# Two-layer trunk with pooling, latent attention and delta-rule branches

A Trainium2 kernel in Tile, and a series of changes to it. Each change is traced through the code, then its result is given.

The kernel runs a two-layer trunk over 256 prompt tokens and 64 sample tokens, with a pooling branch, a latent-attention branch and a delta-rule branch merged through gates. Each weight tile that `load_w` fills is split by `split_w` into `wh` and `wl`, and `mm3` multiplies the parts on TensorE into PSUM tiles that `ps` takes by tag. In the attention part a loop over `bb` gathers pages of cached keys by indirect DMA, forms scores in `sc` over nine values of `k`, and takes the softmax exponentials before `attend` and `combine`. Eight prompt heads are interleaved into that loop by `prompt_scores` and `prompt_attend`, and spare gate products fill further room. Tile derives the semaphores and gives out slots by tag, while `tc.manual_schedule` keeps the instructions of TensorE inside the loop in code order.

## The inputs

The reference program's inputs, by name, type and shape:

~~~text
x_prompt: float32 [1, 256, 1024]
x_sample: float32 [8, 8, 1024]
cache_kv_latent: float32 [2, 160, 128, 256]
cache_k_rope: float32 [2, 160, 128, 32]
state_pool: float32 [2, 8, 15, 512]
state_conv: float32 [2, 8, 3, 1536]
state_delta: float32 [2, 8, 8, 64, 64]
page_table: int32 [8, 16]
norm_g: float32 [2, 1024]
w_in: float32 [2, 1024, 7344]
pool_mix: float32 [2, 4, 128, 128]
pool_scale: float32 [2, 512]
q_norm_g: float32 [2, 384]
w_uq: float32 [2, 384, 768]
kv_norm_g: float32 [2, 256]
w_uk: float32 [2, 256, 8, 64]
w_uv: float32 [2, 256, 8, 64]
conv_w: float32 [2, 4, 1536]
a_log: float32 [2, 8]
dt_bias: float32 [2, 8]
dn_norm_g: float32 [2, 64]
w_br_pool: float32 [2, 512, 1024]
w_br_mla: float32 [2, 512, 1024]
w_br_dn: float32 [2, 512, 1024]
w_out: float32 [2, 1024, 1024]
final_norm_g: float32 [1024]
~~~

## The kernel

This version passes the check below. Parts that the changes do not touch are left out, as marked.

~~~python
import math
from contextlib import ExitStack, contextmanager
import numpy as np
import concourse.bass as bass
import concourse.bacc as _bacc
import concourse.tile as _tile
from concourse import mybir
from concourse.bass_utils import run_bass_kernel_spmd as _run
F32 = mybir.dt.float32
F32R = mybir.dt.float32r
I32 = mybir.dt.int32
AF = mybir.ActivationFunctionType
ALU = mybir.AluOpType
AX = mybir.AxisListType
PSUM = bass.MemoryType.PSUM
DM, TP, TS, T = 1024, 256, 64, 320
NB, NS, NPAGE, PAGE = 8, 8, 16, 128
EPS = 1e-6
SCALE = 96 ** -0.5
NEG = -1e30
WINDOWS = (2, 4, 8, 16)
C_POOL, C_ZPOOL, C_Q, C_KV, C_KR, C_ZMLA = 0, 512, 1024, 1408, 1664, 1696
C_QKV, C_ZDN, C_BETA, C_ALPHA, C_GATE = 2208, 3744, 4256, 4264, 4272
WRAW = 4
RQ = 1
FT, FU, FN = 3, 1, 2
KVB = 8
WSP = 2
THB = 2
NG = 12
ORD0 = (4, 5)
PRM, RNB, STB, XT, WLP = "M", "M", "M", ("A", "B"), 2
WARM, WN, TA = 8, 6, 1
XK, XL, XD = 2, 2, (0, 2, 4)
KS = [{'kk': [1, 1, 2, 3], 'ga': 3, 'gm': [0, 2, 0], 'un': 16, 'gb': 0, 'gc': [0, 0, 0], 'ft': [5, 2, 3, 3, 2], 'fu': [0, 1, 2, 1], 'fn': 3, 'gs': [0, 0, 2, 1, 0], 'gq': 0, 'gp': [0, 0, 0, 0, 0, 1, 1, 0], 'ge': [1, 1, 1], 'ya': 'B', 'zb': 'A', 'fy': [2, 1, 1], 'fz': [1, 1, 1], 'p1': [2, 2, 2, 2], 'p2': [2, 2, 2, 2], 'hd': [3, 0, 2, 1, 1, 1, 0, 0], 'fo': [0, 1, 2, 3, 4, 5, 6, 7, 8, 9, 12, 13, 10, 14, 11, 18, 15, 16, 17, 19], 'to': [0, 2, 6, 1, 3, 5, 7, 13, 14, 8, 15, 16, 18, 9, 17, 10, 4, 11, 12], 'bt': ['A', 'A', 'A', 'A', 'M'], 'lo': [1, 2, 4, 5, 8, 13], 'zp': [-1, -1, -1, 19, -1, -1, -1, -1], 'f8': 3}, {'kk': [1, 1, 2, 3], 'ga': 3, 'gm': [0, 0, 0], 'un': 8, 'gb': 1, 'gc': [0, 0, 0], 'ft': [5, 2, 3, 3, 1], 'fu': [0, 1, 2, 1], 'fn': 3, 'gs': [0, 0, 2, 1, 0], 'gq': 0, 'gp': [0, 0, 0, 0, 0, 1, 1, 0], 'ge': [1, 1, 2], 'ya': 'B', 'zb': 'B', 'fy': [2, 1, 2], 'fz': [1, 0, 1], 'p1': [2, 2, 3, 1], 'p2': [2, 2, 2, 2], 'hd': [3, 0, 2, 1, 1, 1, 0, 0], 'fo': [0, 1, 5, 2, 3, 4, 6, 7, 8, 9, 12, 13, 10, 14, 11, 18, 15, 16, 17, 19], 'to': [0, 2, 5, 1, 6, 3, 7, 13, 14, 8, 15, 16, 18, 9, 17, 10, 4, 11, 12], 'bt': ['A', 'A', 'A', 'M', 'M'], 'lo': [1, 2, 4, 5, 15], 'zp': [-1, -1, -1, 19, -1, -1, -1, -1], 'f8': 3}]
LEVELS = (8, 16, 32)
HD = (2, 1, 1, 1, 1, 1, 1, 0)
def _constants():
    cols, at = [], {}
    def add(name, a):
        full = np.zeros((128, a.shape[1]), np.float32)
        full[: a.shape[0]] = a
        at[name] = (sum(c.shape[1] for c in cols), a.shape[1])
        cols.append(full)
    p = np.arange(128)
    eye = np.eye(128, dtype=np.float32)
    add("ident", eye)
    add("bones", (p[:, None] // 64 == p[None, :] // 64).astype(np.float32))
    add("ones", np.ones((128, 128), np.float32))
    add("sel2", eye[:, :64] + eye[:, 64:])
    diag = np.where(p[None, :] <= p[:, None], 0.0, NEG).astype(np.float32)
    add("causal", np.concatenate([diag, np.zeros((128, 128), np.float32), diag], axis=1))
    s = p % 8
    win = np.full((128, 112), NEG, np.float32)
    for half in range(2):
        r = slice(64 * half, 64 * half + 64)
        win[r, 48 + 8 * half : 56 + 8 * half] = np.where(np.arange(8)[None, :] <= s[r, None], 0.0, NEG)
    add("win", win)
    add("bm", (np.arange(128)[:, None] % 64 // 8 == np.arange(8)[None, :]).astype(np.float32))
    add("okv", np.stack([p % 8 * 4 + a for a in range(4)], axis=1).astype(np.float32))
    add("okr", (p % 8).astype(np.float32)[:, None])
    j, i = p[:, None] % 64, np.arange(64)[None, :]
    rst = np.ones((128, T), np.float32)
    rst[:, :TP:64] = 0.0
    rst[:, TP::8] = 0.0
    add("rst", rst)
    delt = np.zeros((128, 512), np.float32)
    tsel = np.zeros((128, 32), np.float32)
    for h in range(8):
        pr, e = divmod(h, 2)
        delt[64 + h, pr * 64 : pr * 64 + 64] = 1.0
        delt[64 + h, 256 + e * 64 : 320 + e * 64] = 1.0
        delt[32 + h, pr * 128 + e * 64 : pr * 128 + e * 64 + 64] = 1.0
        for n, row in enumerate((0, 32, 64, 96)):
            tsel[row + h, 16 * e + 4 * n + pr] = 1.0
    add("tsel", tsel)
    add("delt", delt)
    add("mask_p", np.where(i >= j, 0.0, NEG).astype(np.float32))
    add("mask_s", np.where((i >= j) & (i // 8 == j // 8), 0.0, NEG).astype(np.float32))
    for m in LEVELS:
        add(f"lvl{m}", ((i // (2 * m) == j // (2 * m)) & (j % (2 * m) < m) & (i % (2 * m) >= m)).astype(np.float32))
    add("up8", ((i > j) & (i // 8 == j // 8)).astype(np.float32))
    add("bd8", (i // 8 == j // 8).astype(np.float32))
    add("eye8", (np.arange(8)[None] == p[:, None] % 8).astype(np.float32))
    add("invcnt", np.tile(np.concatenate([1.0 / np.minimum(np.arange(16) + 1, w) for w in WINDOWS])[None].astype(np.float32), (128, 1)))
    half = 16
    inv = np.power(np.float32(10000.0), -np.arange(half, dtype=np.float32) / np.float32(half)).astype(np.float32)
    pos = np.concatenate([np.arange(TP), np.tile(2048 + np.arange(NS), NB)]).astype(np.float32)
    ang = (pos[:, None] * inv[None, :]).astype(np.float32)
    cos, sin = np.cos(ang).astype(np.float32).T, np.sin(ang).astype(np.float32).T
    add("cos", np.tile(np.concatenate([cos, cos]), (4, 1)))
    add("sin", np.tile(np.concatenate([-sin, sin]), (4, 1)))
    r, tok = p[:, None], np.arange(64)[None, :]
    add("smp", np.concatenate([(r == tok // 16 * 32 + 16 * k + tok % 16) & (tok // 8 % 2 == b) for k in range(2) for b in range(2)], axis=1).astype(np.float32))
    return np.concatenate(cols, axis=1), at
CONST, CAT = _constants()
C_P1, C_ROPE = CAT["rst"][0], CAT["cos"][0]
def trunk(tc, I, O, layers=2):
    nc = tc.nc
    ctx = ExitStack()
    mult, add, sub, amax, amin = ALU.mult, ALU.add, ALU.subtract, ALU.max, ALU.min
    pool = lambda name, **k: ctx.enter_context(tc.tile_pool(name=name, bufs=1, **k))
    per = pool("per")
    banks, wcfg = {}, {}
    @contextmanager
    def phase(name, psum, side="left"):
        with tc.tile_pool(name=name, bufs=1, side=side, reuse_waits="tile") as sb, tc.tile_pool(name=name + "_ps", bufs=1, space=PSUM, reuse_waits="tile") as pp:
# ... lines 108 to 116 left out
    def ps(tag, name):
        return banks["pool"].tile([128, 512], F32, tag=tag, name=name, bufs=banks["n"][tag])
    def enter(*a, **k):
        st = ExitStack()
        return st, st.enter_context(phase(*a, **k))
    cst = per.tile([128, C_P1], F32, name="cst")
    parts = [cst, None, None]
    nc.scalar.dma_start(cst[:, :384], I["consts"][:, :384])
    def c(n):
        k, w = CAT[n]
        i = (k >= C_P1) + (k >= C_ROPE)
        k -= (0, C_P1, C_ROPE)[i]
        return parts[i][:, k : k + w]
    ident, ones, bones, sel2 = c("ident"), c("ones"), c("bones"), c("sel2")
    epsc = per.tile([128, 5], F32, name="epsc")
# ... lines 132 to 137 left out
    def bc(ap, shape):
        return ap.to_broadcast(shape)
# ... lines 140 to 142 left out
    def load_w(src, nk, n):
        raw = per.tile([128, 8, 128], F32, tag="wraw", name="wraw", bufs=WRAW)
        nc.sync.dma_start(raw[:, :nk, :n], src.rearrange("(k p) n -> p k n", p=128))
        return raw
    turn, hold = [0], []
    def split_w(raw, nk, view=None, spare=False):
        turn[0] += 1
        wp, n = (wcfg["pool"], wcfg["n"]) if wcfg and turn[0] % 2 else (per, WSP)
        wh = wp.tile([128, 8, 128], F32R, tag="wh", name="wh", bufs=n)
        wl = wp.tile([128, 8, 128], F32R, tag="wl", name="wl", bufs=n)
        h, lo = wh[:, :nk, :], wl[:, :nk, :]
        if view:
            h, lo = view(h), view(lo)
        i = hold.pop(0) if hold else None
        with tc.issue_after(i.ins) if i else ExitStack():
            act(h, raw, AF.Copy)
        (nc.gpsimd.tensor_tensor if spare or turn[0] in K["lo"] else tt)(lo, raw, h.bitcast(F32), sub)
        return wh, wl
    def split_x(h, lo, x, scale=None):
        if scale is None:
            i = act(h, x, AF.Copy)
            tt(lo, x, h.bitcast(F32), sub)
        else:
            i = act(h, x, AF.Copy, scale=scale)
            stt(lo, x, scale, h.bitcast(F32), mult, sub)
        return i
    def mm3(out, w, x, nk, first=0):
        wh, wl = w
        xh, xl = x
        if l == 0 and turn[0] <= WLP:
            for k in range(nk):
                nc.tensor.matmul(out, wh[:, k, :], xh[:, first + k, :], start=k == 0, stop=False)
                nc.tensor.matmul(out, wh[:, k, :], xl[:, first + k, :], start=False, stop=False)
            for k in range(nk):
                nc.tensor.matmul(out, wl[:, k, :], xh[:, first + k, :], start=False, stop=k == nk - 1)
            return
        for k in range(nk):
            nc.tensor.matmul(out, wh[:, k, :], xh[:, first + k, :], start=k == 0, stop=False)
            nc.tensor.matmul(out, wh[:, k, :], xl[:, first + k, :], start=False, stop=False)
            nc.tensor.matmul(out, wl[:, k, :], xh[:, first + k, :], start=False, stop=k == nk - 1)
    def open1(l):
        pec, ptc = ExitStack(), ExitStack()
        pe = pec.enter_context(tc.tile_pool(name=f"pe_{l}", bufs=1, side="right", reuse_waits="tile"))
        p1c, p1 = enter(f"p1_{l}", dict(zip(("pj", "A", "B", "M"), K["p1"])))
        pt = ptc.enter_context(tc.tile_pool(name=f"pt_{l}", bufs=1, reuse_waits="tile"))
        return pec, pe, p1c, p1, ptc, pt
    K = KS[0]
    opened = open1(0)
    _, _, _, p1, _, pt = opened
    zero = pt.tile([128, 455], F32, tag="V", name="zero", bufs=2)[:, :256]
    nc.vector.memset(zero, 0.0)
# ... lines 194 to 197 left out
    for t, src in enumerate((I["x_prompt"][0, :128], I["x_prompt"][0, 128:], I["x_sample"].rearrange("b s d -> (b s) d"))):
        n = src.shape[0]
        x = pt.tile([128, DM], F32, tag="TS", name="x", bufs=3)[:n]
        nc.sync.dma_start(x, src)
        xnat.append((x, n))
    g8 = pt.tile([8, 128], F32, name="g8")
    nc.scalar.dma_start(g8, I["norm_g"][0].rearrange("(k p) -> k p", p=128))
    ahead = []
    def thin(l):
        raw = per.tile([128, 8, 128], F32, tag="wraw", name="wraw", bufs=WRAW)[:, :, :72]
        nc.gpsimd.memset(raw[:, :, 40:64], 0.0)
        with nc.allow_non_contiguous_dma(reason="thin columns"):
            for col, n, at in ((C_KR, 32, 0), (C_BETA, 8, 32), (C_ALPHA, 8, 64)):
                nc.sync.dma_start(raw[:, :, at : at + n], I["w_in"][l][:, col : col + n].rearrange("(k p) n -> p k n", p=128))
        return raw
    def load_conv(l):
        old = [pt.tile([128, 2, 4, 64], F32, tag="AT", name="old", bufs=3).rearrange("p c q i -> p (c q i)") for _ in range(3)]
        conv_old = I["state_conv"][l].rearrange("b j c -> (b j) c")
        for i in range(3):
            nc.sync.dma_start(old[i][:24, :], conv_old[:, i * 512 : i * 512 + 512])
        return old
# ... lines 219 to 226 left out
    def load_prm(l, nat, qs, after=None):
        r, k = 0, 0
        def rows(src, n, c0=0, step=True):
            nonlocal r, k
            qs[k % len(qs)].dma_start(nat[r : r + n, c0 : c0 + src.shape[1]], src)
            k += 1
            r += n if step else 0
# ... lines 234 to 243 left out
        pr = per.tile([128, 80], F32, name=f"prm{l}")
# ... lines 245 to 248 left out
        ad = per.tile([128, 2], F32, name=f"adt{l}")
# ... lines 250 to 255 left out
    class Norm:
        def __init__(self, pool):
            self.acc = pool.tile([128, T], F32, name="sqa")
            self.warm = pool.tile([128, 1], F32, name="warmn")
            self.pool, self.k = pool, 0
        def add(self, x):
            self.last = self.acc if self.k == 0 else self.pool.tile([128, T], F32, tag="sqx", name="sqx", bufs=2)
            if self.k == WN:
                with tc.issue_after(self.square.ins):
                    act(self.warm, zero_b if last else one_b, AF.Sqrt if last else AF.Ln)
            self.square = act(self.last, x, AF.Square, **(dict(bias=self.warm) if self.k == 7 and WN < 8 else {}))
            if 0 < self.k < 7:
                nc.gpsimd.tensor_tensor(self.acc, self.acc, self.last, add)
            self.k += 1
    def norm_end(nm):
        b = ps("pj", "ss")
        nc.tensor.matmul(b[:, :T], ones, nm.acc, start=True, stop=False)
        nc.tensor.matmul(b[:, :T], ones, nm.last, start=False, stop=True)
        act(rn, b[:, :T], AF.Ln, scale=1.0 / DM, bias=eps_b)
        act(rn, rn, AF.Exp, scale=-0.5)
    rn = per.tile([128, T], F32, name="rn")
    xn = (per.tile([128, 8, T], F32R, name="xnH"), per.tile([128, 8, T], F32R, name="xnL"))
    pin = tc.keep_in_program_order
    r3 = pt.tile([128, 3], F32, name="r3")
    act(r3, bc(one_b, [128, 3]), AF.Ln)
    for t, (x, n) in enumerate(xnat):
        sq = pt.tile([128, 4 * T], F32, tag="l2", name="sq", bufs=2)[:, :DM]
# ... lines 283 to 288 left out
    g0 = pt.tile([128, 8], F32, name="g0")
    pin(act(g0, b[:, :8], AF.Copy))
    xT = p1.tile([128, 8, T], F32, tag="kv5", name="xT", bufs=1)
    tags = [t for t in XT for _ in range(banks["n"][t])]
    bx = []
    def copy_x(k):
        if k in XD:
            nc.vector.tensor_copy(xT[:, k, :], bx[k][:, :T])
        else:
            act(xT[:, k, :], bx[k][:, :T], AF.Copy)
# ... lines 299 to 313 left out
    load_prm(0, pt.tile([128, 512], F32, tag="c6", name="nat", bufs=1)[:80, :128], (nc.gpsimd, nc.scalar), exp)
    b = ps(RNB, "rn")
    for t, (x, n) in enumerate(xnat):
        dg = pt.tile([128, 128], F32, tag="dg", name="dg", bufs=3)
# ... lines 318 to 322 left out
    def rstd(pq, tiles, dim, tag):
        b = ps("M", "ss")
        for k, x in enumerate(tiles):
            sq = pq.tile([128, T], F32, tag="sq", name="sq", bufs=2)
# ... lines 327 to 332 left out
        r = pq.tile([128, T], F32, tag="rs", name="rs", bufs=1)
# ... lines 334 to 336 left out
    for l in range(layers):
        turn[0], K = 0, KS[l]
        P = prm[l]
        g_norm, g_ps, g_q, g_kv = P[:, 0:8], P[:, 8:12], P[:, 12:15], P[:, 15:17]
        g_conv, g_dn, g_fin = P[:, 17:65], P[:, 65:66], P[:, 66:74]
        pec, pe, p1c, p1, ptc, pt = opened if l == 0 else open1(l)
        hkv = pe.tile([128, 2, T], F32, name="hkv")
        chunk = {}
        def proj(col):
            w = split_w(ahead.pop(0) if ahead else load_w(I["w_in"][l][:, col : col + 128], 8, 128), 8)
            b = ps(chunk.get("tag", "pj"), "pj")
            mm3(b[:, :T], w, xn, 8)
            return b[:, :T]
        zs = [None] * 12
        def zproj(i, col):
            b = proj(col)
            z = per.tile([128, T], F32, tag="zs", name="zs", bufs=12)
            tt(z, b, rn, mult)
            t = per.tile([128, T], F32, tag="th", name="th", bufs=THB)
            act(t, z, AF.Tanh, scale=0.5)
            stt(z, t, 1.0, z, add, mult)
            zs[i] = z
# ... lines 359 to 361 left out
        def gate(tag, spare=False):
            n, m = order.pop(0)
            c0 = C_GATE + branches[n][0] * DM + m * 128
            w = split_w(load_w(I["w_in"][l][:, c0 : c0 + 128], 8, 128), 8, spare=spare)
            b = ps(tag, "gate")
            mm3(b[:, :T], w, xn, 8)
            t = per.tile([128, T], F32, tag="gt", name="gt", bufs=NG)
            tt(t, b[:, :T], rn, mult)
            act(t, t, AF.Tanh, scale=0.5)
            early[n, m] = t
        rn_s = rn[:, TP:].rearrange("p (b i) -> p b i", i=8)
        stT = pt.tile([128, 12, 24], F32, name="stT")
        b = ps(STB, "stT")
        old = old0 if l == 0 else load_conv(l)
        spn = pt.tile([128, 8, 64], F32, tag="ATm", name="spn", bufs=3).rearrange("p a b -> p (a b)")[:120]
# ... lines 377 to 380 left out
        cnew = pt.tile([128, 12, 32], F32, name="cnew")
        mixw = pt.tile([128, 4, 128], F32, name="mixw")
        nc.scalar.dma_start(mixw, I["pool_mix"][l].rearrange("g c d -> c g d"))
        spT = pt.tile([128, 480], F32, name="spT")
# ... lines 385 to 388 left out
        def conv(ct):
            b = proj(C_QKV + ct * 128)
            V = pt.tile([128, 455], F32, tag="V", name="V", bufs=2)[:, :347]
# ... lines 392 to 398 left out
            y = pt.tile([128, 455], F32, tag="cy", name="cy", bufs=2)[:, :344]
# ... lines 400 to 403 left out
            t = pt.tile([128, 344], F32, tag="ct", name="ct", bufs=2)
            act(t, y, AF.Tanh, scale=0.5)
            return y, t
        def conv_out(out, y, t):
            stt(out[:, :TP], t[:, :TP], 1.0, y[:, :TP], add, mult)
            f = lambda a: a[:, 259:].rearrange("p (b i) -> p b i", i=11) if a.shape[1] == 347 else None
            ys = bass.AP(y.tensor, y[:, 259:].offset, [y.ap[0], [11, 8], [1, 8]])
            ts = bass.AP(t.tensor, t[:, 259:].offset, [t.ap[0], [11, 8], [1, 8]])
            stt(out[:, TP:].rearrange("p (b i) -> p b i", i=8), ts, 1.0, ys, add, mult)
# ... lines 413 to 416 left out
        tts = [(t, 2 * t, 2 if t < 2 else 1) for t in range(3)]
        def bt(ck, n, k):
            return bc(tok[:, ck : ck + n, 4 * k : 4 * k + 4].unsqueeze(3), [128, n, 4, 64])
        qk = [pt.tile([128, 4, T], F32, name="kk"), p1.tile([128, 4, T], F32, name="qq")]
        l2, done = {}, {}
        def unit(a, p):
            if p == 0:
                l2[a] = pt.tile([128, 4 * T], F32, tag="l2", name="l2", bufs=2).rearrange("p (q n) -> p q n", q=4)
            o = qk[a][:, p, :]
            conv_out(o, *conv(4 - 4 * a + p))
            sq = pt.tile([128, T], F32, tag="sq", name="sq", bufs=2)
# ... lines 428 to 431 left out
        def unit_norm(a, after=None):
            with tc.issue_after(after.ins) if after else ExitStack():
                act(l2[a], l2[a], AF.Ln, scale=0.25, bias=eps_b)
            act(l2[a], l2[a], AF.Exp, scale=-0.5, bias=lnk_b)
            for p in range(4):
                done[a] = tt(qk[a][:, p, :], qk[a][:, p, :], l2[a][:, p, :], mult)
# ... lines 438 to 440 left out
        parts[1] = pt.tile([128, C_ROPE - C_P1], F32, name="cst1")
# ... lines 442 to 447 left out
        kr4 = per.tile([128, T], F32, name="kr4", tag="kr4")
        tt(kr4[0:32, :], bs[0:32, :T], rn[0:32, :], mult)
        SM = pt.tile([128, T], F32, name="SM")
        EG = pt.tile([128, 12], F32, name="EG")
# ... lines 452 to 457 left out
        al = pt.tile([128, 455], F32, tag="cy", name="al", bufs=2)[:, :T]
        t1 = pt.tile([128, 455], F32, tag="cy", name="t1", bufs=2)[:, :T]
# ... lines 460 to 482 left out
        tok = p1.tile([128, 5, 16], F32, name="tok")
# ... lines 484 to 490 left out
        el4 = p1.tile([128, 4, 12], F32, name="el")
# ... lines 492 to 495 left out
        pout = pt.tile([128, 512], F32, name="pout")
        vT = [None] * 4
        def value(p):
            vT[p] = pt.tile([128, T], F32, tag="co", name="co", bufs=4)
            conv_out(vT[p], *conv(8 + p))
        def pooling(g):
            win = WINDOWS[g]
            b = proj(C_POOL + 128 * g)
            U = pt.tile([128, 455], F32, tag="V", name="U", bufs=2)
# ... lines 505 to 509 left out
            u = pt.tile([128, 128], F32, tag="u", name="u", bufs=2)
# ... lines 511 to 515 left out
            while step < win:
                nx = pt.tile([128, 455], F32, tag="cy", name="us", bufs=2)
# ... lines 518 to 520 left out
            d = pt.tile([128, 344], F32, tag="ct", name="d", bufs=2)[:, :T]
# ... lines 522 to 528 left out
            zs[g] = per.tile([128, T], F32, tag="zs", name="zs", bufs=12)
            act(zs[g], b[:, :T], AF.Copy, scale=g_ps[:, g : g + 1])
        def pool_gate(g):
            b = proj(C_ZPOOL + 128 * g)
            z = per.tile([128, T], F32, tag="f", name="z", bufs=2)
            tt(z, b, rn, mult)
            t = per.tile([128, T], F32, tag="th", name="th", bufs=THB)
# ... lines 536 to 538 left out
        def pool_out():
            nc.gpsimd.dma_start(O["p_pool"][l, 0], pout[49:64, :])
            nc.sync.dma_start(O["s_pool"][l][:, 0:7, :], I["state_pool"][l][:, 8:15, :])
            for bb in range(NB):
                nc.gpsimd.dma_start(O["s_pool"][l, bb, 7:15, :], pout[64 + 8 * bb : 72 + 8 * bb, :])
        def tables():
            load_prm(1, pt.tile([128, 512], F32, tag="c6", name="nat", bufs=1)[:80, :128], (nc.sync,))
            ptab = per.tile([128, NB], I32, name="ptab")
# ... lines 547 to 550 left out
            for ll in range(layers):
                off = per.tile([128, 5], F32, name=f"off{ll}")
                nc.vector.tensor_scalar(off[:, 0:4], c("okv"), float(ll * n_pool * 32), None, add)
                nc.vector.tensor_scalar(off[:, 4:5], c("okr"), float(ll * n_pool * 8), None, add)
                ix = per.tile([128, 4, NB], I32, name=f"idx{ll}")
                for a in range(4):
                    nc.vector.tensor_scalar(ix[:, a, :], ptab, 32.0, off[:, a : a + 1], mult, add)
                ir = per.tile([128, NB], I32, name=f"idr{ll}")
# ... lines 559 to 565 left out
        def late_tables():
            with tc.issue_after(done[0].ins) if TA else ExitStack():
                tables()
# ... lines 569 to 579 left out
        def fill(n=1, tag="pj"):
            chunk["tag"] = tag
            for _ in range(n):
                if fillers:
                    fillers.pop(0)()
            chunk["tag"] = "pj"
        qkT = p1.tile([128, 5, 4, 64], F32, name="qkT")
        WT = p1.tile([128, 5, 4, 64], F32, name="WT")
        ATs, TSs, Ds = [], [], []
        a8 = pt.tile([128, 20, 8], F32, name="a8")
        def products(out, a, c0, n, D):
            KK = ps("A", "KK")[:, : n * 256].rearrange("p (c q i) -> p c q i", c=n, q=4)
# ... lines 592 to 597 left out
        for t, c0, n in tts:
            G = ps("B", "G")
            Gd = pt.tile([128, 2, 4, 64], F32, tag="ATm", name="Gd", bufs=3)
# ... lines 601 to 606 left out
            D = qkT[:, c0 : c0 + n]
# ... lines 608 to 613 left out
            AT = pt.tile([128, 2, 4, 64], F32, tag="AT", name="AT", bufs=3)[:, :n]
# ... lines 615 to 617 left out
            x = pt.tile([128, 2, 4, 64], F32, tag="ATm", name="x8", bufs=3)[:, :n].rearrange("p c q i -> p (c q) i")
# ... lines 619 to 624 left out
        R = pt.tile([128, 20, 8], F32, name="R")
        nc.gpsimd.tensor_copy(R[:, :, :7], bc(c("eye8")[:, :7].unsqueeze(1), [128, 20, 7]))
        tt(R[:, :, 7:], bc(c("eye8")[:, 7:].unsqueeze(1), [128, 20, 1]), a8[:, :, 7:], sub)
        for k in range(6, 0, -1):
            n = 8 - k
            X = pt.tile([128, 20, 8], F32, tag="X8", name="X8", bufs=1)
# ... lines 631 to 633 left out
        for t, c0, n in tts:
            TS_ = pt.tile([128, DM], F32, tag="TS", name="TS", bufs=3).rearrange("p (a u i) -> p a u i", a=2, u=8)[:, :, : 4 * n]
# ... lines 636 to 642 left out
        def first(a, m):
            if len(a.shape) == 2:
                return a.rearrange("p (b i) -> p b i", i=2 * m)[:, :, :m]
            return a.rearrange("p u (b i) -> p u b i", i=2 * m)[:, :, :, :m]
        after8 = None
        for m in LEVELS:
            last = m == LEVELS[-1]
            Ys = []
            for t in range(2):
                ATm = pt.tile([128, 8, 64], F32, tag="ATm", name="ATm", bufs=3)
                nc.gpsimd.tensor_tensor(ATm, ATs[t], bc(c(f"lvl{m}").unsqueeze(1), [128, 8, 64]), mult)
                Y = ps("A", "Y")[:, :256].rearrange("p (h i) -> p h i", i=32)
# ... lines 655 to 660 left out
                Yb = pt.tile([128, 8, 32], F32, tag="Yb", name="Yb", bufs=4)
# ... lines 662 to 667 left out
            for t in range(2):
                TS_, Yb = TSs[t], Ys[t]
                Z = ps("B", "Z")[:, :256].rearrange("p (h i) -> p h i", i=32)
# ... lines 671 to 691 left out
        kv5 = p1.tile([128, 8, T], F32, tag="kv5", name="ktv", bufs=1).rearrange("p k n -> p (k n)").rearrange("p (c a q d) -> p c a q d", c=5, a=2, q=4)
        for q in range(3):
# ... lines 694 to 696 left out
            cout = pt.tile([128, 512], F32, tag="c6", name="cout", bufs=1)[:32]
# ... lines 698 to 701 left out
        for t, c0, n in tts:
            for a in range(2):
# ... lines 704 to 710 left out
                else:
                    tt(kv5[:, c0 : c0 + n, 0], b, bt(c0, n, 3), mult)
                    ke = pt.tile([128, 2, 4, 64], F32, tag="ATm", name="ke", bufs=3)[:, :n]
                    tt(ke, b, bt(c0, n, 0), mult)
            TS_ = TSs[t]
            U = ps("A", "U")[:, : n * 256].rearrange("p (c q i) -> p c q i", c=n, q=4)
            W = ps("B", "W")[:, : n * 256].rearrange("p (u i) -> p u i", i=64)
# ... lines 718 to 730 left out
        p2 = p2c.enter_context(tc.tile_pool(name=f"p2_{l}", bufs=1, side="right", reuse_waits="tile"))
        def rope(out, x, n):
            sw = pq.tile([128, T], F32, tag="sw", name="sw", bufs=1)
            nc.vector.stream_shuffle(sw[:n], x, [(i + 16) % 32 for i in range(32)])
            tt(sw[:n], sw[:n], c("sin")[:n], mult)
            tt(out, x, c("cos")[:n], mult)
            tt(out, out, sw[:n], add)
        qn = p2.tile([128, 4, T], F32, name="qn")
        qr = p2.tile([128, 2, T], F32, name="qr")
        krr = p2.tile([128, T], F32, name="krr")
        qlat = p2.tile([128, 2, 8, 64], F32, tag="qlat", name="qlat", bufs=1)
        q4d = tc.dram_tile([32, 8, 9, 64], F32, name=f"q4d{l}")
        so = p2.tile([128, 4, 64], F32, name="so")
        mo = p2.tile([128, 4], F32, name="mo")
        wuv = p2.tile([128, 2, 512], F32, name="wuv")
        ckt = p2.tile([128, 3, 256], F32, name="ckt")
        pqc = ExitStack()
        pq = pqc.enter_context(tc.tile_pool(name=f"pq_{l}", bufs=1, side="right", reuse_waits="tile"))
        cq = (pq.tile([128, 3, T], F32R, name="cqH"), pq.tile([128, 3, T], F32R, name="cqL"))
        hq = pq.tile([128, 3, T], F32, tag="hq", name="hq", bufs=1)
        parts[2] = pq.tile([128, CONST.shape[1] - C_ROPE], F32, name="cst2")
        nc.sync.dma_start(parts[2], I["consts"][:, C_ROPE:])
        wuk = pq.tile([128, 2, 512], F32, name="wuk")
        nc.sync.dma_start(wuk, I["w_uk"][l].rearrange("(c p) h d -> p c (h d)", p=128))
        nc.sync.dma_start(wuv, I["w_uv"][l].rearrange("(c p) h d -> p c (h d)", p=128))
        wukT = pq.tile([128, 4, 256], F32, name="wukT")
# ... lines 757 to 772 left out
        def keys_out():
            krt = pq.tile([128, 3, 32], F32, name="krt")
# ... lines 775 to 787 left out
        def queries():
            r = rstd(pq, [hq[:, i, :] for i in range(3)], 384, "q")
            for i in range(3):
                f = per.tile([128, T], F32, tag="f", name="f", bufs=2)
                stt(f, hq[:, i, :], g_q[:, i : i + 1], r, mult, mult)
                split_x(cq[0][:, i, :], cq[1][:, i, :], f)
        def uq(hh, j):
            if j == 0:
                rq = pq.tile([128, 3, 384], F32, tag="rq", name="rq", bufs=RQ)
# ... lines 797 to 807 left out
            else:
                qx = pq.tile([128, T], F32, tag="qx", name="qx", bufs=1)
                act(qx, b[:, :T], AF.Copy)
                rope(qr[:, hh, :], qx, 128)
        def latent_queries():
# ... lines 813 to 823 left out
            qc = pq.tile([128, 3, T], F32, tag="hq", name="qc", bufs=1).rearrange("p a n -> p (a n)")[:32, :512].rearrange("p (b q) -> p b q", b=8)
# ... lines 825 to 843 left out
        px = pxc.enter_context(tc.tile_pool(name=f"px_{l}", bufs=1, reuse_waits="tile"))
        st = []
        for p in range(4):
            x = px.tile([128, 8, 64], F32, tag="st", name="st", bufs=4)
            nc.scalar.dma_start(x, I["state_delta"][l][:, 2 * p : 2 * p + 2].rearrange("b e d v -> (e d) b v"))
            st.append(x)
        ot = px.tile([128, 4, T], F32, name="ot").rearrange("p q n -> p (q n)").rearrange("p (c q d) -> p c q d", c=5, q=4)
        s = None
        half = lambda tag, name: ps(tag, name)[:, :256].rearrange("p (h i) -> p h i", h=4)
        for ck in range(5):
# ... lines 854 to 856 left out
            if sample:
                wq = px.tile([128, 4, 4, 2, 16], F32, name="wq")
                nc.gpsimd.tensor_copy(wq[:, :, :, 0], WT[:, 4].rearrange("p q (c i) -> p q c i", c=4))
                nc.gpsimd.tensor_copy(wq[:, :, :, 1], qk[1][:, :, TP:].rearrange("p q (c i) -> p q c i", c=4))
                kqs = [px.tile([128, 8, 64], F32, tag="vx", name="kqs", bufs=2).rearrange("p (q b) v -> p q b v", b=2) for _ in halves]
                for e, er in enumerate(halves):
                    KQ = ps("A", "KQ")
# ... lines 864 to 887 left out
            if not sample:
# ... lines 889 to 891 left out
                sn = px.tile([128, 4, 64], F32, tag="s", name="s", bufs=2)
# ... lines 893 to 913 left out
        for p in range(4):
            up = ps("B", "up")
            vx = px.tile([128, 8, 64], F32, tag="vx", name="vx", bufs=2)
# ... lines 917 to 926 left out
        r20 = px.tile([128, 20], F32, name="r20")
# ... lines 928 to 941 left out
        kn = [per.tile([128, 8, 128], F32R, tag=t, name="kn", bufs=WSP).bitcast(F32).rearrange("p (a b) c -> p a (b c)", a=4) for t in ("wh", "wl")]
# ... lines 943 to 945 left out
        for p in range(4):
# ... lines 947 to 949 left out
            for e, er in enumerate(halves):
                act(kn[e][er, p, :], b[er, :TP], AF.Copy)
        pqc.close()
        pxc.close()
        p1c.close()
        kvp = p2c.enter_context(tc.tile_pool(name=f"kv_{l}", bufs=1, side="right", reuse_waits="tile"))
        olat = p2.tile([128, 2, 8, 64], F32, tag="qlat", name="olat", bufs=1)
        p2b, pb = enter(f"pb_{l}", dict(A=2, M=2, S=1), "right")
        pdc = ExitStack()
        pd = pdc.enter_context(tc.tile_pool(name=f"pd_{l}", bufs=1, reuse_waits="tile"))
        vv = pd.tile([128, 2, 512], F32, name="vv")
# ... lines 961 to 965 left out
        qx = [pd.tile([128, TP], F32, name=f"qx{e}") for e in range(2)]
        nc.vector.memset(qx[1][0:32], 0.0)
        KVT = {}
        def gather(bb):
            kr = kvp.tile([128, 512], F32, tag="kr", name="kr", bufs=3)
            at = lambda i: bass.IndirectOffsetOnAxis(ap=i, axis=0)
            if bb % 3 == 2:
                kvs = [per.tile([128, 8, 128], F32, tag="wraw", name="wraw", bufs=WRAW).rearrange("p k n -> p (k n)") for _ in range(4)]
            else:
                kvs = [kvp.tile([128, 1024], F32, tag="kv", name="kv", bufs=KVB) for _ in range(4)]
            for a in (0, 2, 1, 3):
                nc.gpsimd.indirect_dma_start(out=kvs[a], out_offset=None, in_=kv_src, in_offset=at(idx[l][:, a, bb : bb + 1]))
                if a == 0:
                    nc.gpsimd.indirect_dma_start(out=kr, out_offset=None, in_=kr_src, in_offset=at(idr[l][:, bb : bb + 1]))
            KVT[bb] = kvs, kr
        def turned(bb):
            kvs, kr = KVT[bb]
            KT = pd.tile([128, 8, 512], F32, tag="KT", name="KT", bufs=1)
            krT = pd.tile([128, 512], F32, tag="krT", name="krT", bufs=1)
# ... lines 985 to 989 left out
        def scores(bb):
            KT, krT = turned(bb)
            q4 = kvp.tile([128, 9, 64], F32, tag="q4", name="q4", bufs=2)
            for g in range(4):
                nc.gpsimd.dma_start(q4[32 * g : 32 * g + 32], q4d[:, bb])
            S = pb.tile([128, 1024], F32, tag="S", name="S", bufs=2)
            mx = pb.tile([128, 12], F32, tag="mx", name="mx", bufs=2)
            nc.gpsimd.memset(mx, 0.0)
            nc.gpsimd.memset(mx[:, 2:3], NEG)
            own, j = halves[bb % 2], bb // 2
            nc.gpsimd.tensor_copy(mx[own, 2:3], mo[own, j : j + 1])
            sc = banks["pool"].tile([128, 4, 512], F32, tag="S", name="sc", bufs=1)
            for k in range(9):
                for hf in range(2):
                    for g in range(4):
                        r, keys_ = slice(32 * g, 32 * g + 32), slice(256 * hf, 256 * hf + 256)
                        nc.tensor.matmul(
                            sc[64 * hf : 64 * hf + 64, g, :256], q4[r, k, :], krT[r, keys_] if k == 8 else KT[r, k, keys_],
                            start=k == 0, stop=k == 8,
                        )
            nc.vector.tensor_scalar(
                S.rearrange("p (n g r) -> p g n r", n=8, g=4), sc[:, :, :256].rearrange("p g (n r) -> p g n r", n=8), SCALE, None, mult, amax,
                accum_out=mx[:, 1:2],
            )
            tt(mx[:, 3:4], mx[:, 1:2], mx[:, 2:3], amax)
            swap(mx, 3)
            nc.vector.tensor_scalar(mx[:, 4:5], mx[:, 3:4], mx[:, 11:12], -1.0, amax, mult)
            act(S[:, :1024], S[:, :1024], AF.Exp, bias=mx[:, 4:5], accum_out=mx[:, 5:6])
            act(so[own, j], so[own, j], AF.Exp, bias=mx[own, 4:5], accum_out=mx[own, 6:7])
            return S, mx
        def attend(bb, S, mx):
            kvs, _ = KVT[bb]
            PT = pb.tile([128, 1024], F32, tag="PT", name="PT", bufs=1)
            PTn = pb.tile([64, 64], F32, tag="PTn", name="PTn", bufs=2)
            for q in range(2):
                b = ps("M", "PT")
                for i in range(4):
                    o = (4 * q + i) * 128
                    nc.tensor.transpose(b[:, i * 128 : i * 128 + 128], S[:, o : o + 128], ident)
                act(PT[:, q * 512 : q * 512 + 512], b, AF.Copy)
            b = ps("M", "PTn")
            own = halves[bb % 2]
            nc.tensor.transpose(b[:64, :64], so[own, bb // 2], ident[own, own])
            nc.vector.tensor_copy(PTn, b[:64, :64])
            pv = ps("A", "pv")
            for gg in range(2):
                for i in range(4):
                    for hf in range(2):
                        n = 4 * gg + i
                        nc.tensor.matmul(
                            pv[64 * hf : 64 * hf + 64, :256], PT[:, n * 128 + 64 * hf : n * 128 + 64 * hf + 64],
                            kvs[2 * hf + gg][:, i * 256 : i * 256 + 256], start=n == 0, stop=hf != bb % 2 and n == 7,
                        )
            nc.tensor.matmul(pv[own, :256], PTn, ckt[:64, 2, :], start=False, stop=True)
            o = pb.tile([128, 256], F32, tag="o", name="o", bufs=2)
            act(o, pv[:, :256], AF.Copy, scale=mx[:, 10:11])
            return o
        def swap(mx, k):
            for er, other in (halves, halves[::-1]):
                nc.vector.tensor_copy(mx[er, 11:12], mx[other, k : k + 1])
        def weigh(mx):
            tt(mx[:, 9:10], mx[:, 5:6], mx[:, 6:7], add)
            swap(mx, 9)
            tt(mx[:, 10:11], mx[:, 9:10], mx[:, 11:12], add)
            nc.vector.reciprocal(mx[:, 10:11], mx[:, 10:11])
        def combine(bb, o):
            b = ps("M", "olat")
            for cc in range(2):
                nc.tensor.matmul(b[:, cc * 64 : cc * 64 + 64], o[:, cc * 128 : cc * 128 + 128], sel2, start=True, stop=True)
            nc.vector.tensor_copy(
                olat.rearrange("p c h (b s) -> p c h b s", b=8)[:, :, :, bb, :],
                b[:, :128].rearrange("p (c h s) -> p c h s", c=2, h=8),
            )
        def prompt_scores(h):
            p, er = eight[h]
            e, rr = h % 2, slice(32 * (h % 4), 32 * (h % 4) + 32)
            nc.gpsimd.tensor_copy(qx[e][er], qn[er, p, :TP])
            nc.gpsimd.tensor_copy(qx[e][rot[e]], qr[rr, h // 4, :TP])
            kr = slice(0, 128 if e else 96)
            sc = ps("A", "psc")
            for qb in range(2):
                o = sc[:, qb * 128 : 128 + qb * 256]
                nk = 128 + qb * 128
                tq = slice(qb * 128, qb * 128 + 128)
                nc.tensor.matmul(o, qx[e][kr, tq], kn[e][kr, p, :nk], start=True, stop=True)
            S = pd.tile([128, 384], F32, tag="pS", name="pS", bufs=2)
            stt(S, sc[:, :384], SCALE, c("causal"), mult, add)
            st2 = pd.tile([128, 6], F32, tag="st2", name="st2", bufs=2)
            nc.vector.tensor_reduce(st2[:, 0:1], S[:, :128], AX.X, amax, negate=True)
            nc.vector.tensor_reduce(st2[:, 1:2], S[:, 128:], AX.X, amax, negate=True)
            act(S[:, :128], S[:, :128], AF.Exp, bias=st2[:, 0:1], accum_out=st2[:, 2:3])
            act(S[:, 128:], S[:, 128:], AF.Exp, bias=st2[:, 1:2], accum_out=st2[:, 3:4])
            nc.vector.reciprocal(st2[:, 4:6], st2[:, 2:4])
            nc.gpsimd.tensor_scalar(S[:, :128], S[:, :128], st2[:, 4:5], None, mult)
            nc.gpsimd.tensor_scalar(S[:, 128:], S[:, 128:], st2[:, 5:6], None, mult)
            return S
        def prompt_attend(h, S):
            p, er = eight[h]
            b = ps("M", "pT")
            for i in range(3):
                nc.tensor.transpose(b[:, i * 128 : i * 128 + 128], S[:, i * 128 : i * 128 + 128], ident)
            PT = pd.tile([128, 384], F32, tag="pPT", name="pPT", bufs=1)
            act(PT, b[:, :384], AF.Copy)
            vh = slice(h * 64, h * 64 + 64)
            po = ps("M", "po")
            nc.tensor.matmul(po[er, :TP], vv[:, 0, vh], PT[:, :256], start=True, stop=False)
            nc.tensor.matmul(po[er, 128:TP], vv[:, 1, vh], PT[:, 256:], start=False, stop=True)
            stt(zs[4 + p][er, :TP], po[er, :TP], 0.5, zs[4 + p][er, :TP], mult, mult)
        gather(0)
        gather(1)
        gather(2)
        accs = {}
        def split_y(pool, y0):
            yb[y0] = (pool.tile([128, 4, T], F32R, name=f"yH{y0}"), pool.tile([128, 4, T], F32R, name=f"yL{y0}"))
            for i in range(4):
                split_x(yb[y0][0][:, i, :], yb[y0][1][:, i, :], zs[y0 + i])
        def branch(n, m, tag):
            if (n, m) not in early:
                gate("pj")
            t = early[n, m]
            _, wname, y0 = branches[n]
            w = split_w(load_w(I[wname][l][:, m * 128 : m * 128 + 128], 4, 128)[:, :4, :], 4)
            b = ps(tag, "br")
            mm3(b[:, :T], w, yb[y0], 4)
            if n == 0:
                accs[m] = p3a.tile([128, T], F32, tag="acc", name="acc", bufs=4)
                stt(accs[m], t, 1.0, b[:, :T], add, mult)
            else:
                stt(t, t, 1.0, b[:, :T], add, mult)
                nc.gpsimd.tensor_tensor(accs[m], accs[m], t, add)
        S, mx = scores(0)
        before = None
        heads = list(range(8))
        with tc.manual_schedule(engines={mybir.EngineType.PE}):
            for bb in range(NB):
                last_b = bb == NB - 1
                weigh(mx)
                new = [(h, prompt_scores(h)) for h in [heads.pop(0) for _ in range(HD[bb])]]
                if not last_b:
                    nS, nmx = scores(bb + 1)
                for h in new:
                    prompt_attend(*h)
                if last_b:
                    pdc.close()
                    p3e = ExitStack()
                    p3a = p3e.enter_context(tc.tile_pool(name=f"p3a_{l}", bufs=1, reuse_waits="tile"))
                    yb = {}
                    split_y(p3a, 0)
                    for _ in range(K["ge"][0]):
                        gate(K["bt"][1])
                o = attend(bb, S, mx)
                if bb + 3 < NB:
                    gather(bb + 3)
                if before:
                    combine(*before)
                for _ in range(K["gp"][bb]):
                    gate("A", True)
                before = bb, o
                S, mx = nS, nmx
        for _ in range(K["ge"][1]):
            gate(K["bt"][2])
        branch(0, 0, K["bt"][3])
        combine(*before)
        for _ in range(K["ge"][2]):
            gate(K["bt"][2])
        branch(0, 1, K["bt"][4])
        b = ps("A", "oml")
        for p in range(4):
# ... lines 1158 to 1161 left out
        for p in range(4):
            stt(zs[4 + p][:, TP:], b[:, p * 64 : p * 64 + 64], 0.5, zs[4 + p][:, TP:], mult, mult)
        p2b.close()
        p2c.close()
        pec.close()
        last = l == layers - 1
        p3c, p3 = enter(f"p3_{l}", dict(pj=2, A=6) if last else dict(pj=4, A=4))
        wcfg.update(pool=p3, n=2)
        split_y(p3, 8)
        split_y(p3, 4)
        mg = (p3.tile([128, 8, T], F32R, name="mgH"), p3.tile([128, 8, T], F32R, name="mgL"))
        xT = p3.tile([128, 8, T], F32, name="xT")
        nc.gpsimd.dma_start(xT, xs[l])
        for mp in range(4):
            for n in range(3):
                for m in (2 * mp, 2 * mp + 1):
                    if n or m > 1:
                        branch(n, m, "A")
            for m in (2 * mp, 2 * mp + 1):
# ... lines 1181 to 1185 left out
        for mp in range(4):
            for i in range(2):
                m = 2 * mp + i
                w = split_w(load_w(I["w_out"][l][:, m * 128 : m * 128 + 128], 8, 128), 8)
                b = ps("pj", "wo")
                mm3(b[:, :T], w, mg, 8)
                m = 2 * mp + i
                tt(xT[:, m, :], xT[:, m, :], b[:, :T], add)
                if not last:
                    i = split_x(xn[0][:, m, :], xn[1][:, m, :], xT[:, m, :], scale=prm[l + 1][:, m : m + 1])
                nm.add(xT[:, m, :])
                if m == 7 and not last:
                    hold[:] = [None, i]
                if last:
                    f = per.tile([128, T], F32, tag="f", name="f", bufs=2)
# ... lines 1201 to 1211 left out
        else:
            r3 = p3.tile([128, 3], F32, name="r3")
            act(r3, b[:, :3], AF.Sqrt, scale=1.0 / DM, bias=eps_b)
            nc.vector.reciprocal(r3, r3)
            yo = p3.tile([128, 3, DM], F32, name="yo")
# ... lines 1217 to 1225 left out
_INS = ["x_prompt", "x_sample", "cache_kv_latent", "cache_k_rope", "state_pool", "state_conv", "state_delta", "page_table",
        "norm_g", "w_in", "pool_mix", "pool_scale", "q_norm_g", "w_uq", "kv_norm_g", "w_uk", "w_uv", "conv_w", "a_log",
        "dt_bias", "dn_norm_g", "w_br_pool", "w_br_mla", "w_br_dn", "w_out", "final_norm_g"]
_OUTS = [("y_prompt", (1, 256, 1024)), ("y_sample", (8, 8, 1024)),
# ... lines 1230 to 1233 left out
def kernel(**inputs):
    nc = _bacc.Bacc("TRN2", target_bir_lowering=False, num_devices=1)
    arrays, I, O = {}, {}, {}
    for name in _INS:
        a = np.ascontiguousarray(inputs[name])
        arrays[f"in_{name}"] = a
        I[name] = nc.dram_tensor(f"in_{name}", a.shape, mybir.dt.from_np(a.dtype), kind="ExternalInput").ap()
    arrays["in_consts"] = CONST
    I["consts"] = nc.dram_tensor("in_consts", CONST.shape, F32, kind="ExternalInput").ap()
    for name, shape in _OUTS:
        O[name] = nc.dram_tensor(f"out_{name}", shape, F32, kind="ExternalOutput").ap()
# ... lines 1245 to 1249 left out
~~~

## The check

Each version is built for the chip and then run in the instruction-level simulator with its race detector on. The run must end, and the outputs must be finite and agree with the reference within bounds. A version can fail by a data race (a PSUM bank conflict among them), a semaphore race, a deadlock, NaN or inf, wrong values, a read of memory that it has not written, or a refusal by the build. The simulator fills memory that was never written with NaN and refuses most reads of bytes that still belong to an earlier tile. Tile gives a tile its slot at its first write; tiles of one tag take their slots in the order in which the code first writes them, while other ready work may be reordered; a deadlock over slots is found when the kernel is built.

## Change 1, to the kernel above

~~~diff
--- before.py
+++ after.py
@@ -32,9 +32,8 @@
 PRM, RNB, STB, XT, WLP = "M", "M", "M", ("A", "B"), 2
 WARM, WN, TA = 8, 6, 1
 XK, XL, XD = 2, 2, (0, 2, 4)
-KS = [{'kk': [1, 1, 2, 3], 'ga': 3, 'gm': [0, 2, 0], 'un': 16, 'gb': 0, 'gc': [0, 0, 0], 'ft': [5, 2, 3, 3, 2], 'fu': [0, 1, 2, 1], 'fn': 3, 'gs': [0, 0, 2, 1, 0], 'gq': 0, 'gp': [0, 0, 0, 0, 0, 1, 1, 0], 'ge': [1, 1, 1], 'ya': 'B', 'zb': 'A', 'fy': [2, 1, 1], 'fz': [1, 1, 1], 'p1': [2, 2, 2, 2], 'p2': [2, 2, 2, 2], 'hd': [3, 0, 2, 1, 1, 1, 0, 0], 'fo': [0, 1, 2, 3, 4, 5, 6, 7, 8, 9, 12, 13, 10, 14, 11, 18, 15, 16, 17, 19], 'to': [0, 2, 6, 1, 3, 5, 7, 13, 14, 8, 15, 16, 18, 9, 17, 10, 4, 11, 12], 'bt': ['A', 'A', 'A', 'A', 'M'], 'lo': [1, 2, 4, 5, 8, 13], 'zp': [-1, -1, -1, 19, -1, -1, -1, -1], 'f8': 3}, {'kk': [1, 1, 2, 3], 'ga': 3, 'gm': [0, 0, 0], 'un': 8, 'gb': 1, 'gc': [0, 0, 0], 'ft': [5, 2, 3, 3, 1], 'fu': [0, 1, 2, 1], 'fn': 3, 'gs': [0, 0, 2, 1, 0], 'gq': 0, 'gp': [0, 0, 0, 0, 0, 1, 1, 0], 'ge': [1, 1, 2], 'ya': 'B', 'zb': 'B', 'fy': [2, 1, 2], 'fz': [1, 0, 1], 'p1': [2, 2, 3, 1], 'p2': [2, 2, 2, 2], 'hd': [3, 0, 2, 1, 1, 1, 0, 0], 'fo': [0, 1, 5, 2, 3, 4, 6, 7, 8, 9, 12, 13, 10, 14, 11, 18, 15, 16, 17, 19], 'to': [0, 2, 5, 1, 6, 3, 7, 13, 14, 8, 15, 16, 18, 9, 17, 10, 4, 11, 12], 'bt': ['A', 'A', 'A', 'M', 'M'], 'lo': [1, 2, 4, 5, 15], 'zp': [-1, -1, -1, 19, -1, -1, -1, -1], 'f8': 3}]
+KS = [{'kk': [1, 1, 2, 3], 'ga': 3, 'gm': [0, 2, 0], 'un': 16, 'gb': 0, 'gc': [0, 0, 0], 'ft': [5, 2, 3, 3, 2], 'fu': [0, 1, 2, 1], 'fn': 3, 'gs': [0, 0, 2, 1, 0], 'gq': 0, 'gp': [0, 0, 0, 0, 0, 0, 0, 0], 'ge': [1, 1, 1], 'ya': 'B', 'zb': 'A', 'fy': [2, 1, 1], 'fz': [1, 1, 1], 'p1': [2, 2, 2, 2], 'p2': [2, 2, 2, 2], 'hd': [3, 0, 2, 1, 1, 1, 0, 0], 'fo': [0, 1, 2, 3, 4, 5, 6, 7, 8, 9, 12, 13, 10, 14, 11, 18, 15, 16, 17, 19], 'to': [0, 2, 6, 1, 3, 5, 7, 13, 14, 8, 15, 16, 18, 9, 17, 10, 4, 11, 12], 'bt': ['A', 'A', 'A', 'A', 'M'], 'lo': [1, 2, 4, 5, 8, 13], 'zp': [-1, -1, -1, 19, -1, -1, -1, -1], 'f8': 3}, {'kk': [1, 1, 2, 3], 'ga': 3, 'gm': [0, 0, 0], 'un': 8, 'gb': 1, 'gc': [0, 0, 0], 'ft': [5, 2, 3, 3, 1], 'fu': [0, 1, 2, 1], 'fn': 3, 'gs': [0, 0, 2, 1, 0], 'gq': 0, 'gp': [0, 0, 0, 0, 0, 0, 0, 0], 'ge': [1, 1, 2], 'ya': 'B', 'zb': 'B', 'fy': [2, 1, 2], 'fz': [1, 0, 1], 'p1': [2, 2, 3, 1], 'p2': [2, 2, 2, 2], 'hd': [3, 0, 2, 1, 1, 1, 0, 0], 'fo': [0, 1, 5, 2, 3, 4, 6, 7, 8, 9, 12, 13, 10, 14, 11, 18, 15, 16, 17, 19], 'to': [0, 2, 5, 1, 6, 3, 7, 13, 14, 8, 15, 16, 18, 9, 17, 10, 4, 11, 12], 'bt': ['A', 'A', 'A', 'M', 'M'], 'lo': [1, 2, 4, 5, 15], 'zp': [-1, -1, -1, 19, -1, -1, -1, -1], 'f8': 3}]
 LEVELS = (8, 16, 32)
-HD = (2, 1, 1, 1, 1, 1, 1, 0)
 def _constants():
     cols, at = [], {}
     def add(name, a):
@@ -156,7 +155,7 @@
         i = hold.pop(0) if hold else None
         with tc.issue_after(i.ins) if i else ExitStack():
             act(h, raw, AF.Copy)
-        (nc.gpsimd.tensor_tensor if spare or turn[0] in K["lo"] else tt)(lo, raw, h.bitcast(F32), sub)
+        (nc.gpsimd.tensor_tensor if turn[0] in K["lo"] else tt)(lo, raw, h.bitcast(F32), sub)
         return wh, wl
     def split_x(h, lo, x, scale=None):
         if scale is None:
@@ -359,10 +358,10 @@
         branches = ((0, "w_br_pool", 0), (2, "w_br_dn", 8), (1, "w_br_mla", 4))
         order = [(n, 2 * mp + i) for mp in range(4) for n in range(3) for i in range(2)]
         early = {}
-        def gate(tag, spare=False):
+        def gate(tag):
             n, m = order.pop(0)
             c0 = C_GATE + branches[n][0] * DM + m * 128
-            w = split_w(load_w(I["w_in"][l][:, c0 : c0 + 128], 8, 128), 8, spare=spare)
+            w = split_w(load_w(I["w_in"][l][:, c0 : c0 + 128], 8, 128), 8)
             b = ps(tag, "gate")
             mm3(b[:, :T], w, xn, 8)
             t = per.tile([128, T], F32, tag="gt", name="gt", bufs=NG)
@@ -999,13 +998,13 @@
             own, j = halves[bb % 2], bb // 2
             nc.gpsimd.tensor_copy(mx[own, 2:3], mo[own, j : j + 1])
             sc = banks["pool"].tile([128, 4, 512], F32, tag="S", name="sc", bufs=1)
-            for k in range(9):
+            for k in (8, *range(8)):
                 for hf in range(2):
                     for g in range(4):
                         r, keys_ = slice(32 * g, 32 * g + 32), slice(256 * hf, 256 * hf + 256)
                         nc.tensor.matmul(
                             sc[64 * hf : 64 * hf + 64, g, :256], q4[r, k, :], krT[r, keys_] if k == 8 else KT[r, k, keys_],
-                            start=k == 0, stop=k == 8,
+                            start=k == 8, stop=k == 7,
                         )
             nc.vector.tensor_scalar(
                 S.rearrange("p (n g r) -> p g n r", n=8, g=4), sc[:, :, :256].rearrange("p g (n r) -> p g n r", n=8), SCALE, None, mult, amax,
@@ -1120,32 +1119,29 @@
         S, mx = scores(0)
         before = None
         heads = list(range(8))
-        with tc.manual_schedule(engines={mybir.EngineType.PE}):
-            for bb in range(NB):
-                last_b = bb == NB - 1
-                weigh(mx)
-                new = [(h, prompt_scores(h)) for h in [heads.pop(0) for _ in range(HD[bb])]]
-                if not last_b:
-                    nS, nmx = scores(bb + 1)
-                for h in new:
-                    prompt_attend(*h)
-                if last_b:
-                    pdc.close()
-                    p3e = ExitStack()
-                    p3a = p3e.enter_context(tc.tile_pool(name=f"p3a_{l}", bufs=1, reuse_waits="tile"))
-                    yb = {}
-                    split_y(p3a, 0)
-                    for _ in range(K["ge"][0]):
-                        gate(K["bt"][1])
-                o = attend(bb, S, mx)
-                if bb + 3 < NB:
-                    gather(bb + 3)
-                if before:
-                    combine(*before)
-                for _ in range(K["gp"][bb]):
-                    gate("A", True)
-                before = bb, o
-                S, mx = nS, nmx
+        for bb in range(NB):
+            for _ in range(K["gp"][bb]):
+                gate(K["bt"][0])
+            new = [(h, prompt_scores(h)) for h in [heads.pop(0) for _ in range(K["hd"][bb])]]
+            nS, nmx = scores(bb + 1) if bb + 1 < NB else (None, None)
+            weigh(mx)
+            if before:
+                combine(*before)
+            for h in new:
+                prompt_attend(*h)
+            if bb == NB - 1:
+                pdc.close()
+                p3e = ExitStack()
+                p3a = p3e.enter_context(tc.tile_pool(name=f"p3a_{l}", bufs=1, reuse_waits="tile"))
+                yb = {}
+                split_y(p3a, 0)
+                for _ in range(K["ge"][0]):
+                    gate(K["bt"][1])
+            o = attend(bb, S, mx)
+            if bb + 3 < NB:
+                gather(bb + 3)
+            before = bb, o
+            S, mx = nS, nmx
         for _ in range(K["ge"][1]):
             gate(K["bt"][2])
         branch(0, 0, K["bt"][3])
~~~

The change drops the pinned PE order, reorders the `bb` loop with head counts from `K["hd"]`, zeroes `gp`, removes `spare` from `gate`, and issues `k == 8` first in `scores`. Two things are to be checked: whether three `prompt_scores` calls before any `prompt_attend` can all obtain `pS` slots, and whether `start` and `stop` fall on the first and last matmul into each `sc` region.

`K["hd"]` starts with 3 and `pS` has `bufs=2`, so head 2's `stt(S, sc[:, :384], SCALE, c("causal"), mult, add)` waits for head 0's tile. That tile's last readers are the three transposes in `prompt_attend`. They take head 0's finished `S` and `ident` and write an `M` bank, while head 2's `psc` holds an `A` bank, so they need nothing from head 2. No engine is pinned now, so Tile may place them ahead of the waiting VectorE write, and the slot comes free. The later counts 0, 2, 1, 1, 1, 0, 0 never exceed two, and the sum is 8.

In `sc`, `g` selects a 2 KiB bank and `hf` two quadrants, which makes eight regions. Each receives nine matmuls in the order 8, 0 to 7, and Tile tracks writes to the same bytes, so they keep that order without the pin. By the PSUM page of the Trainium skill, a starting matmul clears the written bits of its bank over the quadrants it writes and overwrites there. Only `k == 8`, issued first, starts; the other eight add, and `k == 7` is last. `tensor_scalar` therefore reads the sum of nine.

Verdict: it passes the check.

Result: the version passed the check.

## Change 2, to the kernel above

~~~diff
--- before.py
+++ after.py
@@ -1005,7 +1005,7 @@
                         r, keys_ = slice(32 * g, 32 * g + 32), slice(256 * hf, 256 * hf + 256)
                         nc.tensor.matmul(
                             sc[64 * hf : 64 * hf + 64, g, :256], q4[r, k, :], krT[r, keys_] if k == 8 else KT[r, k, keys_],
-                            start=k == 0, stop=k == 8,
+                            start=k == 8, stop=k == 7,
                         )
             nc.vector.tensor_scalar(
                 S.rearrange("p (n g r) -> p g n r", n=8, g=4), sc[:, :, :256].rearrange("p g (n r) -> p g n r", n=8), SCALE, None, mult, amax,
~~~

The change moves the `start` flag of the score matmuls in `scores` to `k == 8` and the `stop` flag to `k == 7`, with the loop over `range(9)` unchanged. Two things are to be checked: whether the first matmul issued into each region of `sc` is the one that overwrites old contents, and whether the `tensor_scalar` that fills `S` reads the sum over all nine `k`.

`for k in range(9)` issues `k` = 0 first into each of the eight regions of `sc`, and `start=k == 8` is false there. The banks under `sc` are not fresh: `K["p1"]` gives the earlier phase eight one-bank tiles, which is all of PSUM, and after `p1c.close()` the new phase lays its four-bank `S` tile over banks those tiles used. The PSUM page of the Trainium skill says that a matmul without the start flag adds to the old value wherever an earlier matmul left the written bit set. The first product at `k` = 0 therefore reads bytes of a tile of the closed phase, and the simulator refuses that read.

The sum has a fault too, met later because 64 matmuls with `k` below 8 come before it. `k` = 8 starts the region, so it overwrites the eight latent terms, and on a chip `tensor_scalar` would fill `S` from the `krT` product alone. On a chip that overwrite would also remove the stale addend, and the lost terms would remain as wrong scores.

Verdict: it reads memory that it has not written, or goes out of bounds.

Result: the version read memory that it had not written, or went out of bounds.

~~~text
RuntimeError: Attempt to read data for psum tensor sc_3436 (id: 165) accessed memory that's potentially conflicting with
  - ws_2939 (line 118, 
~~~

## Change 3, to the kernel above

~~~diff
--- before.py
+++ after.py
@@ -1118,18 +1118,17 @@
                 stt(t, t, 1.0, b[:, :T], add, mult)
                 nc.gpsimd.tensor_tensor(accs[m], accs[m], t, add)
         S, mx = scores(0)
-        before = None
+        before, waiting = None, []
         heads = list(range(8))
-        with tc.manual_schedule(engines={mybir.EngineType.PE}):
-            for bb in range(NB):
+        for bb in range(NB):
+            with tc.manual_schedule(engines={mybir.EngineType.PE}):
+                weigh(mx)
                 last_b = bb == NB - 1
-                weigh(mx)
-                new = [(h, prompt_scores(h)) for h in [heads.pop(0) for _ in range(HD[bb])]]
                 if not last_b:
                     nS, nmx = scores(bb + 1)
-                for h in new:
-                    prompt_attend(*h)
-                if last_b:
+                else:
+                    for h in waiting:
+                        prompt_attend(*h)
                     pdc.close()
                     p3e = ExitStack()
                     p3a = p3e.enter_context(tc.tile_pool(name=f"p3a_{l}", bufs=1, reuse_waits="tile"))
@@ -1142,10 +1141,15 @@
                     gather(bb + 3)
                 if before:
                     combine(*before)
-                for _ in range(K["gp"][bb]):
-                    gate("A", True)
-                before = bb, o
-                S, mx = nS, nmx
+                if not last_b:
+                    new = [(h, prompt_scores(h)) for h in [heads.pop(0) for _ in range(HD[bb])]]
+                    for h in waiting:
+                        prompt_attend(*h)
+                    waiting = new
+                    for _ in range(K["gp"][bb]):
+                        gate("A", True)
+            before = bb, o
+            S, mx = nS, nmx
         for _ in range(K["ge"][1]):
             gate(K["bt"][2])
         branch(0, 0, K["bt"][3])
~~~

The change opens the pinned PE order once per `bb`, moves `prompt_scores` after `attend` and `combine`, and defers each `prompt_attend` to the next iteration through `waiting`. Two things are to be checked: whether each new `pS` tile gets a slot without the pinned PE order blocking the `prompt_attend` that frees one, and whether every head is attended exactly once before `pdc.close()`.

At `bb` = 0 `HD` gives two heads, which fill both `pS` slots. At `bb` = 1 head 2's matmuls stand in the pinned PE order before the transposes of heads 0 and 1. Those matmuls write a `psc` tile in an `A` bank and touch no `pS` slot. The earlier `psc` tiles were drained into free `pS` slots, and `pv` is drained by `act(o, pv[:, :256], AF.Copy, scale=mx[:, 10:11])`, so an `A` bank comes free. PE then reaches head 0's transposes, which release its `pS` slot, and only then can head 2's `stt` take it. VectorE is not pinned, so that write blocks nothing ahead of it. From `bb` = 2 on, one waiting head and one new head make two tiles.

Iterations 0 to 6 take 2, 1, 1, 1, 1, 1, 1 heads from `heads`, which is all eight. Iteration 1 attends heads 0 and 1, iterations 2 to 6 attend heads 2 to 6, and the `else` arm at `bb` = 7 attends head 7 before `pdc.close()`. Each head multiplies its rows of `zs[4 + p]` once.

Verdict: it passes the check.

Result: the version passed the check.

## Change 4, on top of change 1

~~~diff
--- before.py
+++ after.py
@@ -144,7 +144,7 @@
         nc.sync.dma_start(raw[:, :nk, :n], src.rearrange("(k p) n -> p k n", p=128))
         return raw
     turn, hold = [0], []
-    def split_w(raw, nk, view=None, spare=False):
+    def split_w(raw, nk, view=None):
         turn[0] += 1
         wp, n = (wcfg["pool"], wcfg["n"]) if wcfg and turn[0] % 2 else (per, WSP)
         wh = wp.tile([128, 8, 128], F32R, tag="wh", name="wh", bufs=n)
@@ -1004,7 +1004,7 @@
                         r, keys_ = slice(32 * g, 32 * g + 32), slice(256 * hf, 256 * hf + 256)
                         nc.tensor.matmul(
                             sc[64 * hf : 64 * hf + 64, g, :256], q4[r, k, :], krT[r, keys_] if k == 8 else KT[r, k, keys_],
-                            start=k == 8, stop=k == 7,
+                            start=k == 0, stop=k == 8,
                         )
             nc.vector.tensor_scalar(
                 S.rearrange("p (n g r) -> p g n r", n=8, g=4), sc[:, :, :256].rearrange("p g (n r) -> p g n r", n=8), SCALE, None, mult, amax,
~~~

The change removes the `spare` parameter from `split_w` and sets `start` at `k == 0` and `stop` at `k == 8` in `scores`, whose loop runs over `(8, *range(8))`. Two things are to be checked: whether the `krT` product issued at `k == 8` starts from cleared state and survives in `sc` until `S` is written, and whether every caller of `split_w` fits its new signature.

The loop `for k in (8, *range(8))` issues `k` = 8 first into each of the eight regions of `sc`, and `start=k == 0` is false for it. `sc` covers four banks, and the phase closed by `p1c.close()` had eight one-bank tiles by `K["p1"]`, so every bank of PSUM had an earlier owner whose matmuls wrote it. By the PSUM page of the Trainium skill, only TensorE instructions change the written bits, so closing a phase resets none, and a matmul without the start flag adds where the bit is set. The opening `krT` product therefore reads old bytes of an earlier tile, which the simulator refuses.

The product would not survive either: `k` = 0 comes next with the start flag, clears the bits and overwrites it, so on a chip `S` would lack the rotary term. That loss comes after the first matmul and is met second. On a chip the stale addend would be overwritten with it, leaving scores without that term.

The printed calls of `split_w`, in `proj`, `gate`, `branch` and the output loop, pass only `raw` and `nk`, and its body does not name `spare`.

Verdict: it reads memory that it has not written, or goes out of bounds.

Result: the version read memory that it had not written, or went out of bounds.

~~~text
RuntimeError: Attempt to read data for psum tensor sc_3436 (id: 165) accessed memory that's potentially conflicting with
  - ws_2939 (line 117, 
~~~
